# A change to a kernel

A Trainium2 kernel in raw Bass. Each change is traced through the code before it is run; then its result is given, and at the end why.

## The inputs

From the reference program:

~~~python
D_MODEL = 1024
BATCH = 1
SEQ = 512
DEPTH = 1
DEC_BATCH = 8
DEC_SEQ = 4
PAST_LEN = 1024
PAGE_SIZE = 128
HEAD_DIM = 64
N_Q_HEADS = 8
N_KV_HEADS = 2
Q_PER_KV = N_Q_HEADS // N_KV_HEADS
WINDOW = 128
ATTN_BLOCK = 128
ATTN_WIDTH = N_Q_HEADS * HEAD_DIM
KV_WIDTH = N_KV_HEADS * HEAD_DIM
CONV_WIDTH = D_MODEL // 4
CONV_K = 3
N_MEM = 256
N_MEM_HEADS = 4
MEM_WIDTH = N_MEM_HEADS * HEAD_DIM
MIX_WIDTH = ATTN_WIDTH + CONV_WIDTH + MEM_WIDTH
IN_WIDTH = ATTN_WIDTH + 2 * KV_WIDTH + 3 * CONV_WIDTH + MEM_WIDTH
N_EXPERTS = 32
TOP_K = 4
D_FF = D_MODEL
SWIGLU_LIMIT = 7.0
SWIGLU_ALPHA = 1.702
MOE_BLOCK = 128
EPS = 1e-5
ATTN_SCALE = HEAD_DIM ** -0.5
kernel_name = "hybrid_swa_shortconv_memxattn_moe_step"
_drawn_inputs = setup_inputs
def setup_inputs(seed: int = 0) -> dict:
    key = jax.random.key(seed)
    ks = jax.random.split(key, 24)
    f32 = jnp.float32
    win_len = min(WINDOW, PAST_LEN)
    def nrm(k, shape, scale):
        return jax.random.normal(k, shape, f32) * scale
    return {
        'x_prompt': nrm(ks[0], (BATCH, SEQ, D_MODEL), 1.0),
        'x_sample': nrm(ks[1], (DEC_BATCH, DEC_SEQ, D_MODEL), 1.0),
        'mem_prompt': nrm(ks[2], (BATCH, N_MEM, D_MODEL), 1.0),
        'cache_win_k': nrm(ks[3], (DEPTH, DEC_BATCH, win_len, N_KV_HEADS, HEAD_DIM), 1.0),
        'cache_win_v': nrm(ks[4], (DEPTH, DEC_BATCH, win_len, N_KV_HEADS, HEAD_DIM), 1.0),
        'state_conv': nrm(ks[5], (DEPTH, DEC_BATCH, CONV_K - 1, CONV_WIDTH), 1.0),
        'cache_mem_k': nrm(ks[6], (DEPTH, DEC_BATCH, N_MEM, N_MEM_HEADS, HEAD_DIM), 1.0),
        'cache_mem_v': nrm(ks[7], (DEPTH, DEC_BATCH, N_MEM, N_MEM_HEADS, HEAD_DIM), 1.0),
        'g_attn_norm': 1.0 + nrm(ks[8], (DEPTH, D_MODEL), 0.01),
        'w_in': nrm(ks[9], (DEPTH, D_MODEL, IN_WIDTH), D_MODEL ** -0.5),
        'conv_w': nrm(ks[10], (DEPTH, CONV_K, CONV_WIDTH), CONV_K ** -0.5),
        'attn_sinks': nrm(ks[11], (DEPTH, N_Q_HEADS), 0.5),
        'g_mem_norm': 1.0 + nrm(ks[12], (DEPTH, D_MODEL), 0.01),
        'w_mem_kv': nrm(ks[13], (DEPTH, D_MODEL, 2 * MEM_WIDTH), D_MODEL ** -0.5),
        'g_mix_out': 1.0 + nrm(ks[14], (DEPTH, MIX_WIDTH), 0.01),
        'w_out': nrm(ks[15], (DEPTH, MIX_WIDTH, D_MODEL), MIX_WIDTH ** -0.5),
        'g_ffn_norm': 1.0 + nrm(ks[16], (DEPTH, D_MODEL), 0.01),
        'w_router': nrm(ks[17], (DEPTH, D_MODEL, N_EXPERTS), D_MODEL ** -0.5),
        'b_router': nrm(ks[18], (DEPTH, N_EXPERTS), 0.01),
        'w_gate_up': nrm(ks[19], (DEPTH, N_EXPERTS, D_MODEL, 2 * D_FF), D_MODEL ** -0.5),
        'b_gate_up': nrm(ks[20], (DEPTH, N_EXPERTS, 2 * D_FF), 0.01),
        'w_down': nrm(ks[21], (DEPTH, N_EXPERTS, D_FF, D_MODEL), D_FF ** -0.5),
        'b_down': nrm(ks[22], (DEPTH, N_EXPERTS, D_MODEL), 0.01),
        'g_final': 1.0 + nrm(ks[23], (D_MODEL,), 0.01),
    }
def setup_inputs(seed=0):
    import zlib
    import numpy as np
    out = dict(_drawn_inputs(seed))
    spreads = {}
    factors = {'g_mem_norm': 2.885, 'b_gate_up': 8.0, 'b_down': 8.0, 'g_final': 5.795}
    for name, (base, spread) in spreads.items():
        noise = np.random.default_rng([zlib.crc32(name.encode()), seed]).standard_normal(out[name].shape)
        drawn = base * np.exp(spread * noise) if base else spread * noise
        out[name] = __import__('jax').numpy.asarray(drawn.astype(out[name].dtype))
    for name, factor in factors.items():
        out[name] = (out[name] * factor).astype(out[name].dtype)
    return out
~~~

## The kernel

This version passes the check below. Parts that the changes do not touch are left out, as marked.

~~~python
from contextlib import ExitStack
import numpy as np
import concourse.bass as bass
from concourse import mybir
F32 = mybir.dt.float32
F32R = mybir.dt.float32r
I32 = mybir.dt.int32
U32 = mybir.dt.uint32
ALU = mybir.AluOpType
ACT = mybir.ActivationFunctionType
AX = mybir.AxisListType
P = 128
D = 1024
KD = D // P
NPR, NB, TS = 512, 8, 4
NSM = NB * TS
NT = NPR + NSM
NTT = 5
# ... lines 19 to 21 left out
NE, TOPK = 32, 4
# ... lines 23 to 25 left out
ROWS = [P, P, P, P, NSM]
HALF = NT // 2
BIG = -1e30
CAP = 104
EXTRA = 20
UB = 4
NCH = 6
# ... lines 33 to 48 left out
def constants():
# ... lines 50 to 58 left out
    sb = np.zeros((P, 2, 160), np.float32)
# ... lines 60 to 80 left out
def build(nc, x_prompt, x_sample, mem_prompt, cache_win_k, cache_win_v, win_kT, mem_kT, cache_mem_v,
# ... lines 82 to 85 left out
    with ctx:
# ... lines 87 to 89 left out
        y_tbl = nc.dram_tensor("y_tbl", (NT, D), F32, kind="Internal").ap()
        def sb(name, w, dt=F32):
            return ctx.enter_context(nc.sbuf_tensor(name, [P, w], dt))
        sems = {}
        def sem(name):
            if name not in sems:
                sems[name] = ctx.enter_context(nc.semaphore(name))
            return sems[name]
        with nc.sbuf_tensor("ring", [P, NBUF * CHW], F32) as ring:
            pass
        with ExitStack() as over:
            raw_b = [over.enter_context(nc.sbuf_tensor(f"raw{q}", [P, CHW], F32)) for q in range(NCH)]
        low_b = [sb(f"low{q}", CHW, F32R) for q in range(NCH)]
        high_b = [sb(f"high{i}", HW, F32R) for i in range(HBUF)]
        with nc.sbuf_tensor("area", [P, 8192 + 13 * NT], F32) as area:
            pass
        area_r = sb("area_r", 8192 + 13 * NT, F32R)
        cst = sb("cst", _C["sbias"][0])
        vecs = sb("vecs", 62)
        bias_r = sb("bias_r", 3 * D, F32R)
        pick_r = sb("pick_r", 2 * CAP, F32R)
        wr_t = sb("wr", KD * NE)
        brt = sb("brt", NE)
        small = sb("small", 200)
        us_t = sb("us", 2 * NB * 6)
        lg_t = sb("lg", NTT * (NE + TOPK))
# ... lines 116 to 121 stand in the diff
        ident = c_("ident")
        limit, alimit = c_("limit"), c_("alimit")
        def view(t, off, shape):
            n = int(np.prod(shape))
            names = " ".join(f"d{i}" for i in range(len(shape)))
            ap = t[:, off:off + n]
            if len(shape) == 1:
                return ap
            return ap.rearrange(f"p ({names}) -> p {names}", **{f"d{i}": s for i, s in enumerate(shape)})
        xrow = view(area, 0, [NTT, D])
        memrow = view(area, NTT * D, [2, D])
        junk = view(area, 7 * D, [D])
        wo = view(area, 0, [KD, D])
        zT = view(area, 8192, [13, NT])
        memT = view(area, 8192, [KD, NMEM])
# ... lines 137 to 144 left out
        bias_raw = view(ring, 13632, [3 * D])
# ... lines 146 to 162 left out
        gffn = view(ring, W_OFF + 9216, [D])
        sqs = view(ring, W_OFF + 10240, [2, 3, P])
        a = [0]
        def moe_buf(shape):
            v = view(area, a[0], shape)
            a[0] += int(np.prod(shape))
            return v
        xg = moe_buf([2, D])
        xH, xL, aH, aL = (view(area_r, a[0] + i * KD * CAP, [KD, CAP]) for i in range(4))
        a[0] += 4 * KD * CAP
# ... lines 173 to 175 left out
        yrow = moe_buf([2, D])
        hot = view(area_r, a[0], [2, NTT, CAP])
# ... lines 178 to 184 stand in the diff
        rv_all = view(area_r, a[0] + 2 * NTT * 4, [NVC, NTT, 4])
        a[0] += (2 + NVC) * NTT * 4
        gcol = moe_buf([UB])
        cnt = moe_buf([NE])
# ... lines 189 to 195 stand in the diff
        top = view(ring, R_OFF + 320, [NTT, 8])
        kept = view(ring, R_OFF + 360, [NTT, NE + TOPK])
        gexp = view(ring, R_OFF + 540, [NTT, NE])
        gsum = view(ring, R_OFF + 700, [NTT, 1])
# ... lines 200 to 206 stand in the diff
        wr = wr_t[:, :].rearrange("p (k e) -> p k e", k=KD)
        us = us_t[:, :].rearrange("p (c b r) -> p c b r", c=2, b=NB)
# ... lines 209 to 217 left out
        sink8 = small[:, 172:182]
        selt = small[:, 182:190]
# ... lines 220 to 225 stand in the diff
        def split(ap, n):
            return ap.rearrange("p (a b) -> p a b", a=n)
        def row_tile(r):
            return (memrow[:, r, :], P) if r < 2 else (xrow[0:ROWS[r - 2], r - 2, :], ROWS[r - 2])
        Z_ORDER = [8, 0, 1, 2, 3, 13, 6, 7, 9, 11, 10, 12, 4, 5]
        Z_AT = {t: i for i, t in enumerate(Z_ORDER)}
# ... lines 232 to 237 left out
        PART_ORDER = (0, 2, 1)
# ... lines 239 to 273 left out
        def raw_w(t, part=0, parts=1):
            n = HW // parts
            return view(raw_b[t // 2], (t % 2) * HW + part * n, [n])
        def low_w(t, part=0, parts=1):
# ... lines 278 to 290 left out
        def _(sp):
# ... lines 292 to 295 left out
            sp.dma_start(xrow[0:NSM, 4, :], x_sample.rearrange("b t d -> (b t) d")).then_inc(sem("ld_x4"), 16)
            for c in range(7):
                sp.dma_start(wi[c], w_in[c].rearrange("p (k n) -> p k n", k=KD)).then_inc(sem(f"ld_wi{c}"), 16)
            def load_chunk(e, q):
                src = w_gate_up[e * 4 + q] if q < 4 else w_down[e * 2 + (q - 4)]
                sp.dma_start(raw_b[q][:, :], src).then_inc(sem(f"chunk{q}"), 16)
# ... lines 302 to 309 left out
            sp.wait_ge(sem("bias_low"), 1)
# ... lines 311 to 325 left out
            sp.dma_start(gffn, g_ffn.broadcast_to([P, D])).then_inc(sem("ld_gffn"), 16)
            def load_x(j):
                src = x_prompt[0, j * P:(j + 1) * P, :] if j < 4 else x_sample.rearrange("b t d -> (b t) d")
                sp.dma_start(xr[0:ROWS[j], j % 2, :], src).then_inc(sem(f"ld_xr{j % 2}"), 16)
# ... lines 330 to 335 left out
            for j in range(NTT):
                if j == 1:
                    sp.wait_ge(sem("job_pe"), JB[NU])
# ... lines 339 to 344 stand in the diff
                sp.dma_start(y_tbl[j * P:j * P + ROWS[j], :], hrow[0:ROWS[j], j % 2, :]).then_inc(sem(f"st_h{j % 2}"), 16)
                sp.wait_ge(sem("hn_ready"), j + 1)
                sp.dma_start(hn_tbl[j * P:j * P + ROWS[j], :], hnr[0:ROWS[j], j % 2, :]).then_inc(sem(f"st_hn{j % 2}"), 16)
            sp.wait_ge(sem("lg_pe"), NTT)
            sp.wait_ge(sem("sq_pe"), NTT)
# ... lines 350 to 357 stand in the diff
                sp.wait_ge(sem("w_used"), used)
                load_chunk(expert, q)
# ... lines 360 to 395 left out
            for j in range(NTT):
                sp.dma_start(yf[0:ROWS[j], j, :], y_tbl[j * P:j * P + ROWS[j], :]).then_inc(sem(f"ld_y{j}"), 16)
            for j in range(NTT):
                sp.wait_ge(sem("yf_ready"), j + 1)
                dst = y_prompt[0, j * P:(j + 1) * P, :] if j < 4 else y_sample.rearrange("b t d -> (b t) d")
                sp.dma_start(dst, yf[0:ROWS[j], j, :]).then_inc(sem("st_y"), 16)
            sp.wait_ge(sem("st_y"), 16 * NTT)
        @block.gpsimd
        def _(pool):
            pool.wait_ge(sem("ld_cst"), 16)
            mh = c_("mhalf")
            nc.gpsimd.memset(bias_r[2 * NE:P, :].bitcast(F32), 0.0).then_inc(sem("pad_rows"), 1)
            pool.wait_ge(sem("pad_rows"), 1)
            nc.gpsimd.memset(pick_r[2 * NE:P, :].bitcast(F32), 0.0).then_inc(sem("pad_rows"), 1)
            pool.wait_ge(sem("pad_rows"), 2)
# ... lines 411 to 433 left out
            for j in range(1, NTT):
                mix_scale(j)
                h_scale(j)
                if j == 1:
                    pool.wait_ge(sem("conv_done"), 2)
                    pool.wait_ge(sem("ul_ready"), 1)
                    nc.gpsimd.memset(rv_all.bitcast(F32), 0.0).then_inc(sem("rv_clear"), 1)
# ... lines 441 to 443 left out
                elif j == 2:
                    pool.wait_ge(sem("rv_clear"), 2)
# ... lines 446 to 451 stand in the diff
            def slots(n, k):
                wait(pool, "info_pe", n - 1)
                nc.gpsimd.tensor_copy(rv[:, k % 2], rv_all[:, bass.ds(n, 1)].rearrange("p o j c -> p (o j) c")).then_inc(sem("rv_ready"), 1)
                pool.wait_ge(sem("rv_ready"), n)
            def pick_rows(n, k):
                wait(pool, "w_used", (n - 2) * HALVES + 9)
                nc.gpsimd.tensor_copy(pick_r[0:2 * NE, (k % 2) * CAP:(k % 2 + 1) * CAP],
                                      ptab[0:2 * NE, bass.ds(n, 1)].broadcast_to([2 * NE, CAP])).then_inc(sem("pick_ready"), 1)
                pool.wait_ge(sem("pick_ready"), n + 1)
            pick_rows(0, 0)
            for par, n in ((0, 3), (1, 2)):
                pool.wait_ge(sem(f"st_hn{par}"), 16 * n)
            bound = pool.alloc_register("bound")
            pool.wait_ge(sem("eid_zero"), 1)
            none = pool.value_load(eid_i[0:1, EXTRA:EXTRA + 1], min_val=0, max_val=0)
            def gather(n, k):
                pool.wait_ge(sem("idx_ready"), n + 1)
                pool.reg_add(bound, none, NT - 1)
                nc.gpsimd.indirect_dma_start(
                    xg[0:CAP, k % 2, :], None, hn_tbl[:, :],
                    bass.IndirectOffsetOnAxis(ap=idx_i[0:CAP, k % UB:k % UB + 1].bitcast(U32), axis=0),
                    bounds_check=bound, oob_is_err=False).then_inc(sem("gathered"), 16)
            def scatter(n, k):
                pool.wait_ge(sem("yrow_ready"), n * 2)
                wait(pool, "scattered", n * 16 - 16)
                pool.reg_add(bound, none, NT - 1)
                nc.gpsimd.indirect_dma_start(
                    y_tbl[:, :], bass.IndirectOffsetOnAxis(ap=idx_i[0:CAP, (k - 1) % UB:(k - 1) % UB + 1].bitcast(U32), axis=0),
                    yrow[0:CAP, (k - 1) % 2, :], None,
                    bounds_check=bound, oob_is_err=False, compute_op=ALU.add).then_inc(sem("scattered"), 16)
# ... lines 482 to 485 left out
            def period(n, k, last=False):
                if not last:
                    slots(n + 2, k)
                if not isinstance(n, int) or n > 0:
                    scatter(n, k)
                if not last:
                    pick_rows(n + 2, k)
                    gather(n + 2, k + 2)
            gather(0, 0)
            pool.wait_ge(sem("gates_ready"), 2)
            head(0)
            pool.wait_ge(sem("route_ready"), 1)
# ... lines 498 to 504 stand in the diff
                    period(it * UB + u, u)
            for u in range(UB):
                period(NE - UB + u, u, u == UB - 1)
            with pool.If(flag > 0):
                head(NE)
                with pool.Fori(0, EXTRA // UB) as it:
                    for u in range(UB):
                        period(it * UB + (NE + u), u)
            last = flag * EXTRA + NE
            scatter(last, 0)
            for j in range(NTT):
                pool.wait_ge(sem("ssf_ready"), j + 1)
                nc.gpsimd.tensor_tensor(rsf[0:ROWS[j], j:j + 1], ssf[0:ROWS[j], j:j + 1], mh[0:ROWS[j], 0:1],
                                        ALU.pow).then_inc(sem("rsf_ready"), 1)
        @block.scalar
        def _(ac):
            ac.dma_start(cst[:, :], const_dram[:, 0:_C["sbias"][0]]).then_inc(sem("ld_cst"), 16)
            ac.dma_start(vecs[:, :], vectors).then_inc(sem("ld_vec"), 16)
            for r in range(7):
# ... lines 524 to 528 left out
                wait(ac, "ss_ready", r)
                nc.scalar.activation(junk[0:n], ap, ACT.Square, accum_out=ss7[0:n, r:r + 1]).then_inc(sem("ss_ready"), 1)
# ... lines 531 to 537 stand in the diff
                ac.dma_start(dst[0, :, 0:WIN - TS].rearrange("b s h d -> b (s h d)"),
                             src[0, :, TS:WIN].rearrange("b s h d -> b (s h d)")).then_inc(sem("st_win"), 16)
            for m in range(2):
                ac.wait_ge(sem("mkv_pe"), m + 1)
                nc.scalar.copy(mkv[:, m, :], banks[4 + m][:, :]).then_inc(sem("mkv_ready"), 1)
            ac.wait_ge(sem("mkT_pe"), 1)
            nc.scalar.copy(view(ring, 7424, [512]), banks[7][:, :]).then_inc(sem("mkT_ready"), 1)
            def z_odd(t):
                i = Z_AT[t]
                ac.wait_ge(sem("z_pe"), 2 * i + 2)
                nc.scalar.copy(z_out(t, 1), banks[7][:, 0:HALF]).then_inc(sem("z_act"), 1)
            def softmax_exp(i, between=None):
                kind, n, nh, w = UNITS[i]
                s, par = s_view(i), 8 * (i % 2)
# ... lines 552 to 566 left out
            def probs_out(i, ks):
                kind, n, nh, w = UNITS[i]
                for k in ks:
                    bank = job(JB[i] + k)
                    if kind == "swa":
                        g, half = (k, 1) if n == 0 else (k // 2, k % 2)
                        nc.scalar.copy(pT[:, g * 2 + half, :], bank[:, :]).then_inc(sem("job_out"), 1)
                    elif kind in ("mem", "smem"):
                        nc.scalar.copy(pT[:, k, :], bank[:, :]).then_inc(sem("job_out"), 1)
                    else:
                        nc.scalar.copy(pT[:, 0, 0:256], bank[:, 0:256])
                        nc.scalar.copy(pT[0:32, 1, 0:256], bank[0:32, 256:512]).then_inc(sem("job_out"), 1)
            def rows_out(i):
# ... lines 580 to 582 left out
                nc.scalar.copy(dst, bank[:, 0:w]).then_inc(sem("job_out"), 1)
            def attn_out(i):
                kind, n, nh, w = UNITS[i]
                bank = job(JB[i + 1] - 1)
                if kind == "swa":
                    nc.scalar.copy(zT[:, 0:4, n * P:(n + 1) * P], split(bank[:, :], 4)).then_inc(sem("job_out"), 1)
                elif kind == "mem":
                    nc.scalar.copy(zT[:, 6:8, n * P:(n + 1) * P], split(bank[:, 0:256], 2)).then_inc(sem("job_out"), 1)
# ... lines 591 to 606 left out
            def mix_squares(j):
# ... lines 608 to 611 left out
                wait(ac, "sq_sums", j)
                nc.scalar.activation(sq[:, :, 0:n], zT[:, 0:8, j * P:j * P + n], ACT.Square).then_inc(sem("sq_ready"), 1)
            def h_T(j):
                n = ROWS[j]
                for half in range(2):
                    ac.wait_ge(sem("hT_pe"), 2 * j + half + 1)
                    nc.scalar.copy(hnT[:, j % 2, half * 4:half * 4 + 4, 0:n],
                                   split(ring_bank("hT", j, half)[:, :], 4)[:, :, 0:n]).then_inc(sem("hT_ready"), 1)
            def h_square(j):
                n = ROWS[j]
                ac.wait_ge(sem("h_part"), 6 * (j + 1))
                wait(ac, f"st_hn{j % 2}", 16 * (j // 2))
                nc.scalar.activation(hnr[0:n, j % 2, :], hrow[0:n, j % 2, :], ACT.Square, accum_out=ssh[0:n, j:j + 1]).then_inc(sem("ssh_raw"), 1)
            def gate_exp(j0, j1, n):
                ac.wait_ge(sem("lgm_ready"), j1)
# ... lines 627 to 634 stand in the diff
            z_odd(13)
            ac.wait_ge(sem("vk_pe"), 1)
            nc.scalar.copy(kvr[:, 0:4, P:256], split(banks[4][:, :], 4)).then_inc(sem("kvr_act"), 1)
# ... lines 638 to 691 left out
            gate_exp(NTT - 1, NTT, NSM)
            def high_part(n, i, last=False):
                d, t = half_at(i, last)
                ac.wait_ge(sem(f"chunk{t // 2}"), n * 16 + 16 * (d + 1))
                wait(ac, "w_used", place(n, i) - (HBUF - 1))
# ... lines 697 to 702 stand in the diff
                                         ACT.Copy, scale=gcol[0:CAP, (k - 1) % UB:(k - 1) % UB + 1]).then_inc(sem("yrow_ready"), 1)
            def gate_over(n, fh):
                ac.wait_ge(sem("w_used"), n * HALVES + 4 * fh + 4)
                nc.scalar.activation(gt[0:CAP, fh, :], banks[2 * fh][0:CAP, :], ACT.Relu, bias=limit[0:CAP], scale=-1.0).then_inc(sem("over_ready"), 1)
            def gate_sigmoid(n, fh):
                wait(ac, "glu_ready", n * 2 + (fh - 1))
                ac.wait_ge(sem("over_ready"), n * 2 + (fh + 1))
                nc.scalar.activation(sg[0:CAP, fh, :], gt[0:CAP, fh, :], ACT.Sigmoid, bias=alimit[0:CAP], scale=-ALPHA).then_inc(sem("sig_ready"), 1)
            def act_high(n, fh):
                ac.wait_ge(sem("act_pe"), n * 2 + (fh + 1))
                nc.scalar.copy(aH[:, 4 * fh:4 * fh + 4, :], split(banks[6 + fh][:, 0:4 * CAP], 4)).then_inc(sem("act_high"), 1)
            def x_high(n):
                for half in range(2):
                    ac.wait_ge(sem("xg_pe"), n * 2 + (half + 1))
                    nc.scalar.copy(xH[:, 4 * half:4 * half + 4, :], split(banks[half][:, 0:4 * CAP], 4)).then_inc(sem("x_high"), 1)
# ... lines 718 to 721 left out
            def period(n, k, last=False):
                for i in range(10 if last else HALVES):
                    if i == 0 and (not isinstance(n, int) or n > 0):
                        y_rows(n, k, n * HALVES + 2)
                    if i == 2:
                        gate_over(n, 0)
                        gate_sigmoid(n, 0)
                    if i == 6:
                        gate_over(n, 1)
                        if not last:
# ... lines 732 to 737 stand in the diff
                        act_high(n, 1)
            ac.wait_ge(sem("lg_pe"), NTT)
            ac.wait_ge(sem("sq_pe"), NTT)
            for par, n in ((0, 3), (1, 2)):
                ac.wait_ge(sem(f"st_h{par}"), 16 * n)
# ... lines 743 to 748 stand in the diff
            for u in range(UB):
                period(u, u)
            with ac.Fori(1, NE // UB - 1) as it:
                for u in range(UB):
                    period(it * UB + u, u)
            for u in range(UB):
                period(NE - UB + u, u, u == UB - 1)
            with ac.If(flag > 0):
                head(NE)
                with ac.Fori(0, EXTRA // UB) as it:
                    for u in range(UB):
                        period(it * UB + (NE + u), u)
            y_rows(flag * EXTRA + NE, 0, flag * (EXTRA * HALVES + 2) + NE * HALVES)
            ac.dma_start(gfin, g_final.rearrange("(a n) -> a n", a=1).broadcast_to([P, D])).then_inc(sem("ld_gf"), 16)
            for j in range(NTT):
                n = ROWS[j]
                ac.wait_ge(sem(f"ld_y{j}"), 16)
                wait(ac, "ssf_raw", j)
# ... lines 767 to 770 left out
        def _(dv):
# ... lines 772 to 781 left out
            def ms(r):
                n = row_tile(r)[1]
                dv.wait_ge(sem("ss_ready"), r + 1)
                v.tensor_scalar(ms7[0:n, r:r + 1], ss7[0:n, r:r + 1], 1.0 / D, EPS, ALU.mult, ALU.add).then_inc(sem("ms_ready"), 1)
# ... lines 786 to 806 left out
            link(v.tensor_tensor(selt, sink[:, 0:8], c_("sel"), ALU.mult))
            link(v.reduce_sum(sink[:, 8:9], selt, axis=AX.X))
            link(v.tensor_copy(sink[:, 9:10], sink[:, 8:9]))
            link(v.tensor_scalar(sink8, sink, 1.0 / SCALE, None, ALU.mult))
            for c in range(2):
# ... lines 812 to 817 stand in the diff
                dv.wait_ge(sem("z_pe"), 2 * i + 1)
                v.tensor_copy(z_out(t, 0), banks[6][:, 0:HALF]).then_inc(sem("z_dve"), 1)
# ... lines 820 to 823 left out
            def scores(i):
                kind, n, nh, w = UNITS[i]
                s, par = s_view(i), 8 * (i % 2)
# ... lines 827 to 839 left out
                if kind in ("swa", "sswa"):
# ... lines 841 to 843 left out
                    v.tensor_tensor(sarg[:, par:par + nh], negm[:, par:par + nh], sink[:, sk], ALU.add).then_inc(sem("negm_ready"), 1)
                else:
                    v.tensor_scalar(negm[:, par:par + nh], mx[:, 0:nh], -SCALE, None, ALU.mult).then_inc(sem("negm_ready"), 1)
# ... lines 847 to 895 left out
            def square_sums(j):
                n, par = ROWS[j], j % 2
                dv.wait_ge(sem("sq_ready"), j + 1)
                wait(dv, "sq_pe", j - 1)
                v.tensor_reduce(sqs[:, par, 0, 0:n], sq[:, 0:4, 0:n].rearrange("p t n -> p n t"), AX.X, ALU.add)
                v.tensor_reduce(sqs[:, par, 1:3, 0:n], sq[:, 4:8, 0:n].rearrange("p (c t) n -> p c n t", c=2), AX.X, ALU.add).then_inc(sem("sq_sums"), 1)
# ... lines 902 to 908 left out
            def h_parts(j, xs):
                n, par = ROWS[j], j % 2
                if xs[0] == 0:
                    dv.wait_ge(sem("rs3_ready"), j + 1)
                    dv.wait_ge(sem(f"ld_xr{par}"), 16 * (j // 2 + 1))
                    wait(dv, f"st_h{par}", 16 * (j // 2))
                for x in xs:
                    part = PART_ORDER[x % 3]
                    cols = slice((x // 3) * 512, (x // 3 + 1) * 512)
                    dv.wait_ge(sem("h_pe"), j * 6 + x + 1)
                    wait(dv, "h_part", j * 6 + x)
                    v.scalar_tensor_tensor(
                        out=hrow[0:n, par, cols], in0=ring_bank("part", j, x)[0:n, :], scalar=rs3[0:n, j * 3 + part:j * 3 + part + 1],
                        in1=xr[0:n, par, cols] if x % 3 == 0 else hrow[0:n, par, cols], op0=ALU.mult, op1=ALU.add).then_inc(sem("h_part"), 1)
            def h_norm(j):
                n, par = ROWS[j], j % 2
                dv.wait_ge(sem("ssh_raw"), j + 1)
                v.tensor_scalar(ssh[0:n, j:j + 1], ssh[0:n, j:j + 1], 1.0 / D, EPS, ALU.mult, ALU.add).then_inc(sem("ssh_ready"), 1)
# ... lines 927 to 931 left out
            def logits(j):
                n, par = ROWS[j], j % 2
                dv.wait_ge(sem("lg_pe"), j + 1)
                v.tensor_tensor(lg[0:n, j, 0:NE], ring_bank("lg", j, 0)[0:n, 0:NE], brt[0:n, :], ALU.add).then_inc(sem("lg_ready"), 1)
            def choose(j):
# ... lines 937 to 941 left out
                v.tensor_tensor(lm[0:n, j, :], lg[0:n, j, 0:NE], top[0:n, j, TOPK:TOPK + 1].broadcast_to([n, NE]), ALU.subtract).then_inc(sem("lgm_ready"), 1)
# ... lines 943 to 948 left out
            def gates(j0, j1, n, count):
# ... lines 950 to 955 left out
                link(v.tensor_reduce(total, g, AX.X, ALU.add))
                link(v.reciprocal(inv, total))
                link(v.tensor_tensor(gate[0:n, j0:j1, 0:NE], g, inv.broadcast_to([n, j1 - j0, NE]), ALU.mult))
                gate_parts(n, j0, j1, 0, NE).then_inc(sem("gates_ready"), 1)
            def places(j0, j1, n):
# ... lines 961 to 963 left out
                link(v.scalar_tensor_tensor(out=pt, in0=pos, scalar=1.0, in1=chosen[0:n, j0:j1, :], op0=ALU.add, op1=ALU.mult))
                link(v.tensor_scalar(posm[0:n, j0:j1, 0:NE], pt, -1.0, None, ALU.add))
            def first_slots(j0, j1):
                return v.tensor_tensor(hot[:, 0, j0:j1, :], c_("slot").rearrange("p (o s) -> p o s", o=1).broadcast_to([P, j1 - j0, CAP]),
                                       posm[:, j0:j1, 0:1].broadcast_to([P, j1 - j0, CAP]), ALU.is_equal)
# ... lines 969 to 975 stand in the diff
            z_even(2)
            for t in range(4, 8):
# ... lines 978 to 984 left out
            v.tensor_copy(kvr[0:NSM, 4, P:256], banks[5][0:NSM, 0:P]).then_inc(sem("kvr_dve"), 1)
            v.tensor_copy(kvr[:, 3, 0:P], banks[5][:, P:256]).then_inc(sem("kvr_dve"), 1)
            v.tensor_copy(kvr[0:NSM, 4, 0:P], banks[5][0:NSM, 256:384]).then_inc(sem("kvr_dve"), 1)
# ... lines 988 to 1017 left out
            v.tensor_copy(ulr[0:18], split(banks[7][0:18, 256:512], 2)).then_inc(sem("ulr_ready"), 1)
# ... lines 1019 to 1046 left out
            def hot_slots(n, k):
                wait(dv, "info_pe", n - 1)
                v.tensor_tensor(hot[:, k % 2], c_("slot").rearrange("p (o s) -> p o s", o=1).broadcast_to([P, NTT, CAP]),
                                posm[:, :, bass.ds(n, 1)].broadcast_to([P, NTT, CAP]), ALU.is_equal).then_inc(sem("hot_ready"), 1)
            def slot_info(n, k):
                dv.wait_ge(sem("info_pe"), n + 1)
                wait(dv, "scattered", n * 16 - 48)
                info = banks[6][0:CAP, 416:420]
                v.tensor_scalar(idx_i[0:CAP, k % UB:k % UB + 1], info[:, 0:1], float(NT), None, ALU.add).then_inc(sem("idx_ready"), 1)
                v.tensor_reduce(gcol[0:CAP, k % UB:k % UB + 1], info[:, 1:3], AX.X, ALU.add).then_inc(sem("gcol_ready"), 1)
# ... lines 1057 to 1108 left out
            def x_low(n):
                for half in range(2):
                    hs = slice(half * 4, half * 4 + 4)
                    dv.wait_ge(sem("x_high"), n * 2 + (half + 1))
                    v.tensor_tensor(xL[:, hs, :], split(banks[half][:, 0:4 * CAP], 4), xH[:, hs, :], ALU.subtract).then_inc(sem("x_low"), 1)
            def act_low(n, fh):
                hs = slice(fh * 4, fh * 4 + 4)
                dv.wait_ge(sem("act_high"), n * 2 + (fh + 1))
                v.tensor_tensor(aL[:, hs, :], split(banks[6 + fh][:, 0:4 * CAP], 4), aH[:, hs, :], ALU.subtract).then_inc(sem("act_low"), 1)
            def low_part(n, i, last=False):
                t = half_at(i, last)[1]
                dv.wait_ge(sem("w_high"), place(n, i) + 1)
                v.tensor_tensor(low_w(t), raw_w(t), high_w(i), ALU.subtract).then_inc(sem("w_low"), 1)
            def clip_up(n, fh):
                dv.wait_ge(sem("w_used"), n * HALVES + 4 * fh + 4)
                wait(dv, "act_pe", n * 2 + (fh - 1))
                v.tensor_scalar(up[0:CAP, fh, :], banks[2 * fh + 1][0:CAP, :], LIMIT, -LIMIT, ALU.min, ALU.max).then_inc(sem("up_ready"), 1)
            def swiglu(n, fh):
# ... lines 1127 to 1132 left out
                v.scalar_tensor_tensor(out=u, in0=u, scalar=1.0, in1=g, op0=ALU.add, op1=ALU.mult).then_inc(sem("glu_ready"), 1)
# ... lines 1134 to 1139 left out
            def period(n, k, last=False):
                for i in range(10 if last else HALVES):
                    if i == 2:
                        clip_up(n, 0)
                    if i == 6:
                        clip_up(n, 1)
                        if not last:
                            x_low(n + 1)
                    if i == (8 if last else 9):
                        act_low(n, 1)
                    if i == 10:
                        slot_info(n + 2, k + 2)
                    low_part(n, i + 2, last)
                    if i == 0 and not last:
                        hot_slots(n + 2, k)
                    if i == 2:
                        swiglu(n, 0)
                    if i == 4:
                        act_low(n, 0)
                    if i == 6:
                        swiglu(n, 1)
# ... lines 1161 to 1176 left out
            for j in range(NTT):
                n = ROWS[j]
                dv.wait_ge(sem("ssf_raw"), j + 1)
                v.tensor_scalar(ssf[0:n, j:j + 1], ssf[0:n, j:j + 1], 1.0 / D, EPS, ALU.mult, ALU.add).then_inc(sem("ssf_ready"), 1)
# ... lines 1181 to 1184 left out
        def _(pe):
            mm, tr = nc.tensor.matmul, nc.tensor.transpose
# ... lines 1187 to 1217 left out
            def z_half(t, half):
# ... lines 1219 to 1223 left out
                wait(pe, "z_act" if half else "z_dve", i)
# ... lines 1225 to 1351 left out
            def kv_rows():
# ... lines 1353 to 1359 left out
                tr(banks[5][0:NSM, 256:384], zT[:, 8, NPR:NT], ident).then_inc(sem("vk_pe"), 1)
# ... lines 1361 to 1365 left out
            def part(j, x):
# ... lines 1367 to 1379 left out
            def router_rows(j):
                n, par = ROWS[j], j % 2
# ... lines 1382 to 1388 left out
            def router(j):
                n, par = ROWS[j], j % 2
# ... lines 1391 to 1497 left out
            def info(n, k):
                pe.wait_ge(sem("hot_ready"), n + 1)
                pe.wait_ge(sem("rv_ready"), n)
                wait(pe, "gcol_ready", n)
                for j in range(NTT):
                    last = mm(banks[6][0:CAP, 416:420], hot[:, k % 2, j, :], rv[:, k % 2, j, :], start=(j == 0), stop=(j == NTT - 1))
                last.then_inc(sem("info_pe"), 1)
            def x_rows(n, k):
                pe.wait_ge(sem("gathered"), n * 16 + 16)
                wait(pe, "glu_made", n * 2 - 1)
                for half in range(2):
                    for q in range(4):
                        kk = half * 4 + q
                        last = tr(banks[half][:, q * CAP:(q + 1) * CAP], xg[0:CAP, k % 2, kk * P:(kk + 1) * P], ident[0:CAP, 0:CAP])
                    last.then_inc(sem("xg_pe"), 1)
            def act_rows(n, fh):
                pe.wait_ge(sem("glu_ready"), n * 2 + (fh + 1))
                if fh == 0:
                    pe.wait_ge(sem("gcol_ready"), n + 2)
# ... lines 1517 to 1524 stand in the diff
                return pick_r[:, (k % 2) * CAP:(k % 2 + 1) * CAP]
            def gate_up(n, i, last, k):
# ... lines 1527 to 1529 left out
                if t % 2 == 0:
                    mm(bank, pick(k), bias_r[:, q * 512:(q + 1) * 512], start=True, stop=False)
                pe.wait_ge(sem("w_low"), place(n, i) + 1)
                wh, wl = split(high_w(i), 4), split(low_w(t), 4)
                for c in range(4):
                    kk = (t % 2) * 4 + c
                    ins = products(bank, xH[:, kk, :], xL[:, kk, :], wh[:, c, :], wl[:, c, :], kk == KD - 1)
                ins.then_inc(sem("w_used"), 1)
            def down(n, i, last, middle=None):
                t = half_at(i, last)[1]
                f0 = (t - 8) * 2
                if f0 % 4 == 0:
                    pe.wait_ge(sem("act_low"), n * 2 + (f0 // 4 + 1))
                pe.wait_ge(sem("w_low"), place(n, i) + 1)
                wh, wl = split(high_w(i), 2), split(low_w(t), 2)
                for c in range(2):
# ... lines 1546 to 1559 stand in the diff
                pe.wait_ge(sem("pick_ready"), m + 1)
                gate_up(m - 1, 10, True, 0)
# ... lines 1562 to 1578 stand in the diff
                    pe.wait_ge(sem("x_low"), n * 2 + 4)
                    pe.wait_ge(sem("pick_ready"), n + 2)
                    gate_up(n, 8, last, k + 1)
                    act_rows(n, 1)
                    gate_up(n, 9, last, k + 1)
                    info(n + 2, k)
                down(n, 8 if last else 10, last)
                down(n, 9 if last else 11, last)
            pe.wait_ge(sem("pad_rows"), 2)
            pe.wait_ge(sem("hot_ready"), 1)
            pe.wait_ge(sem("gates_ready"), 2)
# ... lines 1590 to 1595 stand in the diff
            for u in range(UB):
                period(u, u)
            with pe.Fori(1, NE // UB - 1) as it:
                for u in range(UB):
                    period(it * UB + u, u)
            for u in range(UB):
                period(NE - UB + u, u, u == UB - 1)
            with pe.If(flag > 0):
                head(NE)
                with pe.Fori(0, EXTRA // UB) as it:
                    for u in range(UB):
                        period(it * UB + (NE + u), u)
# ... lines 1608 to 1648 left out
~~~

## The check

Each version is built for the chip and then run in the instruction-level simulator with its race detector on. The run must end, and the outputs must be finite and agree with the reference within bounds. A version can fail by a data race, a semaphore race, a deadlock, NaN or inf, wrong values, a read of memory that it has not written, or a refusal by the build. The simulator fills memory that was never written with NaN and refuses most reads of bytes that still belong to an earlier tile.

## Change 1, to the kernel above

~~~diff
--- before.py
+++ after.py
@@ -116,6 +116,7 @@
         flag_i = sb("flag_i", 1, I32)
         eid_i = sb("eid_i", EXTRA + 1, I32)
         idx_i = sb("idx_i", UB, I32)
+        row_i = sb("row_i", NTT, I32)
         def c_(name, rows=P):
             a, b = _C[name]
             return cst[0:rows, a:b]
@@ -178,7 +179,11 @@
         a[0] += 2 * NTT * CAP
         NVC = NE + EXTRA + 2
         a_free = a[0]
-        a[0] = 8192 + 9 * NT
+        gate3 = view(area, a_free - 2 * NTT * CAP - D, [NTT, P])
+        gate3T = view(area_r, a_free, [NTT, P])
+        bias4 = view(area, a_free + NTT * P, [D])
+        a[0] = a_free + NTT * P + D
+        assert a[0] >= 8192 + 9 * NT
         posm = moe_buf([NTT, NVC])
         gate = moe_buf([NTT, NVC])
         rv = view(area_r, a[0], [2, NTT, 4])
@@ -189,7 +194,7 @@
         ptab = moe_buf([NVC])
         nbig = max(NTT * TOPK, EXTRA) * NE
         big1, big2, big3 = (view(area, 2 * D + i * nbig, [nbig]) for i in range(3))
-        wk = view(area, 2 * D + 3 * nbig, [12, NTT * NE])
+        wk = view(area, 2 * D + 3 * nbig - 512, [12, NTT * NE])
         R_OFF = NCH * CHW + (HBUF - 1) * HW
         chosen = view(ring, R_OFF, [NTT, NE])
         lm = view(ring, R_OFF + 160, [NTT, NE])
@@ -200,7 +205,7 @@
         ginv = view(ring, R_OFF + 705, [NTT, 1])
         place1 = view(ring, R_OFF + 710, [NTT, NE])
         assert a[0] <= 8192 + 13 * NT, a[0]
-        assert 2 * D + 3 * nbig + 12 * NTT * NE <= 8448
+        assert 2 * D + 3 * nbig - 512 + 12 * NTT * NE <= 2 * D + 4 * KD * CAP
         yf = view(ring, 2 * CHW, [NTT, D])
         jf = view(ring, 2 * CHW + NTT * D, [D])
         gfin = view(ring, 2 * CHW + (NTT + 1) * D, [D])
@@ -220,6 +225,10 @@
         G_ATTN, G_MEM, G_MIX, CONVW, STATE = 0, 8, 16, 24, 30
         psum = ctx.enter_context(nc.psum_tensor("psum", [P, 8 * 512], F32))
         banks = [psum[:, i * 512:(i + 1) * 512] for i in range(8)]
+        def bias_bank(j, half):
+            return banks[((4, 5), (3, 7))[j % 2][half]]
+        def bias_row(j):
+            return yrow[:, j % 2, :] if j < 4 else bias4
         def wait(eng, name, value):
             if not isinstance(value, int) or value > 0:
                 eng.wait_ge(sem(name), value)
@@ -339,6 +348,9 @@
                     sp.wait_ge(sem("st_out"), 16 * N_OUT_STORES)
                     for q in range(4):
                         load_chunk(0, q)
+                if j == NTT - 1:
+                    sp.wait_ge(sem("h_part"), 6 * j + 4)
+                    load_chunk(0, 4)
                 sp.wait_ge(sem("h_part"), 6 * (j + 1))
                 if j + 2 < NTT:
                     load_x(j + 2)
@@ -350,8 +362,8 @@
             for par, n in ((0, 3), (1, 2)):
                 sp.wait_ge(sem(f"st_h{par}"), 16 * n)
                 sp.wait_ge(sem(f"st_hn{par}"), 16 * n)
-            for q in range(4, NCH):
-                load_chunk(0, q)
+            sp.wait_ge(sem("gathered"), 16)
+            load_chunk(0, 5)
             sp.wait_ge(sem("route_ready"), 1)
             flag = sp.value_load(flag_i[0:1, 0:1], min_val=0, max_val=1)
             def refill(q, expert, used):
@@ -446,6 +458,7 @@
                     nc.gpsimd.tensor_copy(ptab[:, 0:NE], c_("eye2"))
                     nc.gpsimd.tensor_copy(rv_all[:, :, :, 0], c_("tokid").rearrange("p (o j) -> p o j", o=1).broadcast_to([P, NVC, NTT])).then_inc(sem("tables_ready"), 1)
             pool.wait_ge(sem("h_pe"), 6 * NTT)
+            nc.gpsimd.memset(gate3, 0.0).then_inc(sem("gate3_zero"), 1)
             nc.gpsimd.memset(xg, 0.0).then_inc(sem("zeroed"), 1)
             pool.wait_ge(sem("zeroed"), 1)
             pool.wait_ge(sem("tables_ready"), 1)
@@ -498,7 +511,20 @@
             flag = pool.value_load(flag_i[0:1, 0:1], min_val=0, max_val=1)
             for par, n in ((0, 3), (1, 2)):
                 pool.wait_ge(sem(f"st_h{par}"), 16 * n)
-            for u in range(UB):
+            def add_bias(j):
+                pool.wait_ge(sem("bias_row"), 2 * j + 2)
+                pool.reg_add(bound, none, NT - 1)
+                nc.gpsimd.indirect_dma_start(
+                    y_tbl[:, :], bass.IndirectOffsetOnAxis(ap=row_i[0:ROWS[j], j:j + 1].bitcast(U32), axis=0),
+                    bias_row(j)[0:ROWS[j], :], None,
+                    bounds_check=bound, oob_is_err=False, compute_op=ALU.add).then_inc(sem(f"bias_added{j if j == 4 else j % 2}"), 16)
+            pool.wait_ge(sem("row_ready"), 1)
+            for j in range(NTT):
+                add_bias(j)
+            period(0, 0)
+            for par, times in ((0, 2), (1, 2), (4, 1)):
+                pool.wait_ge(sem(f"bias_added{par}"), 16 * times)
+            for u in range(1, UB):
                 period(u, u)
             with pool.Fori(1, NE // UB - 1) as it:
                 for u in range(UB):
@@ -531,7 +557,7 @@
             ac.dma_start(sink[:, 0:8], attn_sinks[0:1, :].broadcast_to([P, 8])).then_inc(sem("ld_sm"), 16)
             ac.dma_start(brt[:, :], b_router[0:1, :].broadcast_to([P, NE])).then_inc(sem("ld_sm"), 16)
             ac.dma_start(wr, w_router[0].rearrange("(k p) e -> p k e", p=P)).then_inc(sem("ld_sm"), 16)
-            for g in range(2):
+            for g in range(3):
                 ac.dma_start(bias_raw[g * NE:(g + 1) * NE], biases).then_inc(sem("ld_b"), 16)
             ac.dma_start(sbias, const_dram[:, _C["sbias"][0]:NCONST].rearrange("p (r k) -> p r k", r=2)).then_inc(sem("ld_sb"), 16)
             for dst, src in ((o_wks, cache_win_k), (o_wvs, cache_win_v)):
@@ -627,8 +653,10 @@
                 nc.scalar.activation(gexp[0:n, j0:j1, :], lm[0:n, j0:j1, :], ACT.Exp).then_inc(sem("gexp_ready"), 1)
             for t in (8, 0):
                 z_odd(t)
-            ac.wait_ge(sem("ld_b"), 32)
-            nc.scalar.copy(bias_r[0:2 * NE, :], bias_raw[0:2 * NE]).then_inc(sem("bias_high"), 1)
+            ac.wait_ge(sem("ld_b"), 48)
+            ac.wait_ge(sem("pad_rows"), 1)
+            nc.scalar.copy(bias_r[0:2 * NE, :], bias_raw[0:2 * NE])
+            nc.scalar.copy(bias_r[2 * NE:3 * NE, 2 * D:3 * D], bias_raw[2 * NE:3 * NE, 2 * D:3 * D]).then_inc(sem("bias_high"), 1)
             for t in (1, 2, 3):
                 z_odd(t)
             softmax_exp(0)
@@ -697,6 +725,9 @@
                 nc.scalar.copy(high_w(i), raw_w(t)).then_inc(sem("w_high"), 1)
             def y_rows(n, k, used):
                 ac.wait_ge(sem("w_used"), used)
+                if isinstance(n, int) and n == 1:
+                    for par, times in ((0, 2), (1, 2), (4, 1)):
+                        ac.wait_ge(sem(f"bias_added{par}"), 16 * times)
                 wait(ac, "scattered", n * 16 - 32)
                 for half in range(2):
                     nc.scalar.activation(yrow[0:CAP, (k - 1) % 2, half * 512:(half + 1) * 512], banks[4 + half][0:CAP, :],
@@ -732,6 +763,8 @@
                             x_high(n + 1)
                         gate_sigmoid(n, 1)
                     high_part(n, i + 3, last)
+                    if isinstance(n, int) and n == 0 and i in (0, 1, 2, 3, 4):
+                        bias_evict(i)
                     if i == 4:
                         act_high(n, 0)
                     if i == (7 if last else 8):
@@ -743,6 +776,22 @@
                 ac.wait_ge(sem(f"st_hn{par}"), 16 * n)
             for i in (10, 11, 12):
                 high_part(-1, i, True)
+            ac.wait_ge(sem("gates_ready"), 2)
+            ac.wait_ge(sem("gate3_zero"), 1)
+            for c, part in enumerate((1, 2, 1)):
+                last = nc.scalar.copy(gate3[:, :, c * NE:(c + 1) * NE], rv_all[:, 0:NE, :, part].rearrange("p e j -> p j e"))
+            last.then_inc(sem("gate3_ready"), 1)
+            ac.wait_ge(sem("gate3_pe"), 1)
+            nc.scalar.copy(gate3T[:, 0:4, :], split(banks[4][:, :], 4))
+            nc.scalar.copy(gate3T[:, 4, 0:NSM], banks[5][:, 0:NSM]).then_inc(sem("gate3T_ready"), 1)
+            def bias_evict(j):
+                n = ROWS[j]
+                if j in (2, 3):
+                    ac.wait_ge(sem(f"bias_added{j % 2}"), 16)
+                for half in range(2):
+                    ac.wait_ge(sem("bias_pe"), 2 * j + half + 1)
+                    nc.scalar.copy(bias_row(j)[0:n, half * 512:(half + 1) * 512],
+                                   bias_bank(j, half)[0:n, :]).then_inc(sem("bias_row"), 1)
             ac.wait_ge(sem("route_ready"), 1)
             flag = ac.value_load(flag_i[0:1, 0:1], min_val=0, max_val=1)
             head(0)
@@ -812,6 +861,9 @@
                 src = vecs[:, STATE:STATE + 32].rearrange("p (b r c) -> p c b r", b=NB, r=2)[:, c]
                 v.tensor_copy(us[:, c, :, 0:2], src)
             v.memset(eid_i[:, EXTRA:EXTRA + 1], 0).then_inc(sem("eid_zero"), 1)
+            for j in range(NTT):
+                last = v.tensor_scalar(row_i[:, j:j + 1], c_("tokid")[:, j:j + 1], float(NT), None, ALU.add)
+            last.then_inc(sem("row_ready"), 1)
             link(v.memset(lg[:, :, NE:NE + TOPK], SENTINEL))
             def z_even(t):
                 i = Z_AT[t]
@@ -969,7 +1021,10 @@
             z_even(8)
             z_even(0)
             dv.wait_ge(sem("bias_high"), 1)
-            v.tensor_tensor(bias_r[NE:2 * NE, :], bias_raw[NE:2 * NE], bias_r[NE:2 * NE, :], ALU.subtract).then_inc(sem("bias_low"), 1)
+            v.tensor_tensor(bias_r[2 * NE:3 * NE, 2 * D:3 * D], bias_raw[2 * NE:3 * NE, 2 * D:3 * D],
+                            bias_r[2 * NE:3 * NE, 2 * D:3 * D], ALU.subtract)
+            v.tensor_tensor(bias_r[NE:2 * NE, 0:2 * D], bias_raw[NE:2 * NE, 0:2 * D], bias_r[NE:2 * NE, 0:2 * D],
+                            ALU.subtract).then_inc(sem("bias_low"), 1)
             z_even(1)
             for t in range(4):
                 gain(t)
@@ -1517,8 +1572,8 @@
                 for q in range(4):
                     last = tr(banks[6 + fh][:, q * CAP:(q + 1) * CAP], up[0:CAP, fh, q * P:(q + 1) * P], ident[0:CAP, 0:CAP])
                 last.then_inc(sem("act_pe"), 1)
-            def products(bank, high, low, wh, wl, stop):
-                mm(bank, high, wh, start=False, stop=False)
+            def products(bank, high, low, wh, wl, stop, start=False):
+                mm(bank, high, wh, start=start, stop=False)
                 mm(bank, low, wh, start=False, stop=False)
                 return mm(bank, high, wl, start=False, stop=stop)
             def pick(k):
@@ -1546,14 +1601,23 @@
                     for dh in range(2):
                         cols = slice(dh * 512, (dh + 1) * 512)
                         ins = products(banks[4 + dh][0:CAP, :], aH[:, f0 + c, :], aL[:, f0 + c, :], wh[:, c, cols], wl[:, c, cols],
-                                       f0 + c == KD - 1)
+                                       f0 + c == KD - 1, f0 + c == 0)
                     if c == 0 and middle:
                         act_rows(n, 1)
                 ins.then_inc(sem("w_used"), 1)
-            def down_bias(n, k):
-                wait(pe, "yrow_ready", n * 2)
-                for dh in range(2):
-                    mm(banks[4 + dh][0:CAP, :], pick(k), bias_r[:, 2048 + dh * 512:2048 + (dh + 1) * 512], start=True, stop=False)
+            def gate_rows():
+                pe.wait_ge(sem("gate3_ready"), 1)
+                for j in range(4):
+                    tr(banks[4][:, j * P:(j + 1) * P], gate3[:, j, :], ident)
+                tr(banks[5][:, 0:NSM], gate3[0:NSM, 4, :], ident[0:NSM, 0:NSM]).then_inc(sem("gate3_pe"), 1)
+            def bias_term(j):
+                n = ROWS[j]
+                pe.wait_ge(sem("gate3T_ready"), 1)
+                if j >= 2:
+                    pe.wait_ge(sem("bias_row"), 2 * j - 2)
+                for half in range(2):
+                    mm(bias_bank(j, half)[0:n, :], gate3T[:, j, 0:n], bias_r[:, 2 * D + half * 512:2 * D + (half + 1) * 512],
+                       start=True, stop=True).then_inc(sem("bias_pe"), 1)
             def head(m):
                 x_rows(m, 0)
                 pe.wait_ge(sem("x_low"), m * 2 + 2)
@@ -1562,17 +1626,29 @@
                 gate_up(m - 1, 11, True, 0)
                 info(m + 1, 1)
             def period(n, k, last=False):
+                first = isinstance(n, int) and n == 0
+                if first:
+                    bias_term(0)
+                    bias_term(1)
                 gate_up(n, 0, last, k)
                 gate_up(n, 1, last, k)
                 wait(pe, "glu_made", n * 2)
                 gate_up(n, 2, last, k)
+                if first:
+                    bias_term(2)
+                    bias_term(3)
                 gate_up(n, 3, last, k)
+                if first:
+                    bias_term(4)
+                    pe.wait_ge(sem("bias_row"), 8)
                 gate_up(n, 4, last, k)
                 act_rows(n, 0)
                 gate_up(n, 5, last, k)
                 if not last:
                     x_rows(n + 1, k + 1)
-                down_bias(n, k)
+                if first:
+                    pe.wait_ge(sem("bias_row"), 2 * NTT)
+                wait(pe, "yrow_ready", n * 2)
                 down(n, 6, last)
                 down(n, 7, last, middle=last)
                 if not last:
@@ -1590,6 +1666,7 @@
             for j in range(NTT):
                 last = mm(banks[6][0:CAP, 416:420], hot[:, 0, j, :], rv_all[:, 0, j, :], start=(j == 0), stop=(j == NTT - 1))
             last.then_inc(sem("info_pe"), 1)
+            gate_rows()
             pe.wait_ge(sem("route_ready"), 1)
             flag = pe.value_load(flag_i[0:1, 0:1], min_val=0, max_val=1)
             head(0)
~~~

### Trace

1. Hunks in order.
 - `row_i`, 5 int32 words.
 - Area layout: `gate3` over the second half of `yrow`; `gate3T` and `bias4` after `a_free`; `posm` and everything after it moved.
 - `wk` moved down 512 words, with a new assert.
 - `bias_bank` (banks 4/5 and 3/7) and `bias_row`.
 - SP: chunk 4 loaded at `h_part` 28, chunk 5 after `gathered` 16.
 - Pool: `gate3` memset, `add_bias` DMAs on `bias_added0/1/4`, final waits.
 - ACT: third bias load, split `bias_r` copy, wait in `y_rows`, `gate3`/`gate3T` copies, `bias_evict`.
 - DVE: `row_i`, two subtracts.
 - PE: `down_bias` replaced by `gate_rows`, `bias_term` and a start flag in `products`.

2. Space. `xg` ends at 2048 and the four operand blocks at 2048 + 4*8*104 = 5376. The old bound 8448 suggests 3072 words in the omitted buffers, which puts `yrow` at 8448–10496, `hot` at 10496–11536 and `a_free` at 11536. Then `a[0]` = 11536 + 640 + 1024 = 13200, above 13088. Adding `posm` 270, `gate` 270, `rv` and `rv_all` 1120, `gcol` 4, `cnt` 32 and `ptab` 54 gives 14950, below 15264. The second assert: 2048 + 1920 - 512 + 1920 = 5376, exactly the bound. Both hold.

3. Does `wk` collide with `big3`? `big3` spans 3328–3968 and `wk` now starts at 3456, so only the first 128 words of `big3` stay apart. 128 is `TOPK*NE`, which would fit a smaller use, but the uses of `big3` and `wk` are left out. This stays open and is not counted as a fault.

4. Are the new area tenants laid over live `zT`? `gate3` is at 9472–10112, inside `zT` tiles 2 and 3. Its memset follows `pool.wait_ge(sem("h_pe"), 6 * NTT)`, so every output matmul has read `zT`. ACT's squares read `zT` too; Pool's own `mix_scale(4)` comes earlier and handles scales derived from those squares, though its body is left out. `gate3T` and `bias4` are written by ACT later still, after `gate3_pe`. `ptab` stays within tile 12, as before, behind `conv_done` 2.

5. Bias rows. Rows 0:32 hold high parts. Rows 32:64 hold low parts for columns 0:2D and high parts for 2D:3D. Rows 64:96 hold the low part for 2D:3D. `enumerate((1, 2, 1))` gives gate-high, gate-low, gate-high, so the product is gH*bH + gL*bH + gH*bL, the usual three-product split. Does the pad memset wipe rows 64:96? `ac.wait_ge(sem("pad_rows"), 1)` precedes the copy, and Pool itself waits for 1 before its second increment, so the value cannot come from the other memset. Rows 96:128 are zero on both sides: bias memset, and `gate3` memset columns 96:128. `gate_up` still picks rows 0:64 in columns below 2D. The three loads reach 48, matching the wait. The subtracts use inputs starting at one partition, 64 or 32.

6. Gate transposition. ACT waits `gates_ready` 2 and `gate3_zero`, then fills 96 columns; partitions 32 and up of tile 4 in `rv_all` come from the `rv_all` memset, so nothing unwritten is read. Four transposes fill bank 4 and one fills bank 5 with 32 columns. Earlier readers of banks 4 and 5 that are visible precede `gates_ready`. `gate3T[:, 4, 0:NSM]` is exactly what `bias_term(4)` reads.

7. Period 0, bank by bank. Terms 0 and 1 write 4/5 and 3/7 before `gate_up(0, 0)`. Term 0 waits `gate3T_ready`, so ACT has finished reading 4/5. Term 2 waits `bias_row` 2, term 3 waits 4, term 4 waits 6: each is the eviction of the same pair. Does `gate_up` write bank 3 under an eviction? By the `clip_up` counts bank 3 begins at t=6, which is i=4, behind `pe.wait_ge(sem("bias_row"), 8)`. Bank 7 is next used by `act_rows(n, 1)`, later. `down` on 4/5 follows `bias_row` 10.

8. Deadlock by hand.
 - ACT i=0 converts place 5, needing `w_used` 2, which `head` supplies; evict 0 then needs only terms issued first.
 - i=1 needs `w_used` 3.
 - i=2 needs 4, then evict 2 needs `bias_added0` 16, which Pool can issue on `bias_row` 2, and term 2, which follows `gate_up(0, 2)` whose high weights were converted by ACT's `head`.
 - i=3 needs 5, then evict 3. PE's term 4 needs `bias_row` 6 and then 8, both now available.
 - i=4 needs 6, given by `gate_up(0, 3)`; evict 4 reaches 10.

 Pool delays its `period(0, 0)` until `bias_row` 10; PE needs that period's `slots(2)` only at `info(2)`, the end of the trip. No cycle appears.

9. `yrow` reuse. Evict 2 and 3 wait for the DMA reading the same half. `y_rows(1, 1)` overwrites half 0 only after 32, 32 and 16 on the three semaphores; later trips follow on the same engine. The second add of each parity is issued only after the first completed, through ACT's wait, so increments do not mix.

10. DRAM. Do accumulates meet other writes of `y_tbl`? The Trainium skill's DMA page warns that an accumulating DMA beside another access of the same bytes loses writes, and asks for a semaphore wait. Pool waits `st_h` first; the five adds name disjoint rows; `scatter(1)` comes after the `bias_added` waits. Indices: `tokid + NT`, the same arithmetic as `idx_i`, so a token's own row. The bias sum replaces the per-expert bias times gate, so values agree.

11. PSUM start flags. With `down_bias` gone, `f0 + c == 0` sets start on the first product of each of banks 4 and 5, once per expert, t=8 being first in the last trip also. The wait `yrow_ready` is kept ahead of `down`.

12. Chunk 4 early. At `h_part` 28, x=3 of tile 4 has finished, the last read of `xr` (`x % 3 == 0`). Does raw buffer 4 also hold `hrow`, `hnr` or `gffn`? `W_OFF`, `hrow` and `hnr` are left out; the value 28 fits a buffer ending with `xr`. Chunk 5 keeps the old store waits. Its `gathered` 16 comes from gather 0, which needs `info(0)`, and ACT uses chunks 0 and 1 before that. `gather(1)` needs `info(1)`, which PE issues after its own `gathered` wait.

13. No visible line fails. The riskiest new access is `bias_term(3)` in bank 3 beside the `gate_up` stream, closed by `bias_row` 8; the unseen risks are the `wk` shift and the chunk 4 placement. The forecast is a pass.

Verdict before the run: it passes the check (chance of passing: 77 in 100).

### Result

The version passed the check.

## Why change 1 passed

A near version failed with a semaphore race:

~~~text
SemaphoreRace: Activation (I-1876) waits for semaphore $180 bias_added >= 16, which can be met by Pool (I-1061) (incremented it to 16) and also by Pool (I-1064) (incremented it to 32): on hardware the wait may pass after either.
~~~

From that version to this one:

~~~diff
--- before.py
+++ after.py
@@ -518,10 +518,11 @@
                     y_tbl[:, :], bass.IndirectOffsetOnAxis(ap=row_i[0:ROWS[j], j:j + 1].bitcast(U32), axis=0),
                     bias_row(j)[0:ROWS[j], :], None,
-                    bounds_check=bound, oob_is_err=False, compute_op=ALU.add).then_inc(sem("bias_added"), 16)
+                    bounds_check=bound, oob_is_err=False, compute_op=ALU.add).then_inc(sem(f"bias_added{j if j == 4 else j % 2}"), 16)
             pool.wait_ge(sem("row_ready"), 1)
             for j in range(NTT):
                 add_bias(j)
             period(0, 0)
-            pool.wait_ge(sem("bias_added"), 16 * NTT)
+            for par, times in ((0, 2), (1, 2), (4, 1)):
+                pool.wait_ge(sem(f"bias_added{par}"), 16 * times)
             for u in range(1, UB):
                 period(u, u)
@@ -726,5 +727,6 @@
                 ac.wait_ge(sem("w_used"), used)
                 if isinstance(n, int) and n == 1:
-                    ac.wait_ge(sem("bias_added"), 16 * NTT)
+                    for par, times in ((0, 2), (1, 2), (4, 1)):
+                        ac.wait_ge(sem(f"bias_added{par}"), 16 * times)
                 wait(ac, "scattered", n * 16 - 32)
                 for half in range(2):
@@ -786,5 +788,5 @@
                 n = ROWS[j]
                 if j in (2, 3):
-                    ac.wait_ge(sem("bias_added"), 16 * (j - 1))
+                    ac.wait_ge(sem(f"bias_added{j % 2}"), 16)
                 for half in range(2):
                     ac.wait_ge(sem("bias_pe"), 2 * j + half + 1)
~~~

The easiest place to break is the reuse of the two `yrow` halves. `bias_evict(2)` overwrites the half that the DMA of `add_bias(0)` still reads, so ACT must know that this particular DMA has finished.

In the near version every add incremented one `bias_added`, and ACT waited for `16 * (j - 1)`, which is 16 for j = 2. Pool issues `add_bias(0)` on `bias_row` 2 and `add_bias(1)` on `bias_row` 4, and nothing makes the second wait for the first. The message names Pool I-1061 (to 16) and I-1064 (to 32), likely those two, as both able to meet the wait.

Here the name is `f"bias_added{j if j == 4 else j % 2}"` and ACT waits `f"bias_added{j % 2}"` at 16. `add_bias(2)` needs `bias_row` 6, which `bias_evict(2)` completes only after ACT has passed 16 on `bias_added0`. `add_bias(3)` stands likewise behind 16 on `bias_added1`, with `bias_row` 8. `bias_added4` has one producer. So each wait for 16 has a single possible DMA behind it.

The deciding rule is in the message. The Trainium skill's DMA page agrees: two DMAs in flight on one semaphore can satisfy a wait meant for one of them.

The trace in hindsight. The forecast was right. Step 9 decided it: each parity has its own semaphore, and the second add of each parity is issued only after ACT's wait on the first. The final step ranked the bank 3 access as riskiest instead.



Several steps rest on left-out lines: step 2 infers the 3072 omitted words, step 7 infers the `gate_up` banks from the `clip_up` counts, step 8 assumes `HBUF` and `place` for its `w_used` numbers and relies on ACT's unprinted `head`, and step 12 guesses the overlap of raw buffer 4. The result settles, for the simulator, the doubt on the early chunk 4 load. A chip is not run.

To carry over. When several DMAs that can be in flight together signal completion for buffers about to be reused, check that each wait can be met only by the DMAs that it counts, and that the next DMA on that semaphore is issued only after the wait has passed or after the DMAs that it counts have completed.
